# A change to a kernel

A Trainium2 kernel in raw Bass. Each change is traced through the code before it is run; then its result is given, and at the end why.

## The inputs

From the reference program:

~~~python
D_MODEL = 1024
BATCH = 1
SEQ = 512
DEPTH = 2
DEC_BATCH = 8
DEC_SEQ = 1
PAST_LEN = 2048
PAGE_SIZE = 128
N_A_LAYERS = DEPTH // 2
N_B_LAYERS = DEPTH - N_A_LAYERS
GROUP_CH = 16
N_GROUPS = D_MODEL // GROUP_CH
STATE_P = 64
DT_MIN = 0.001
DT_MAX = 0.1
N_HEADS = 16
HEAD_NOPE = 64
HEAD_ROPE = 32
HEAD_V = 64
KV_RANK = 256
Q_RANK = 384
ROPE_BASE = 10000.0
Q_BLOCK = 128
D_FF = 2816
FFN_RES = 0.5
EPS = 1e-6
NEG_BIG = -1e30
kernel_name = "yoco_s5_mla_macaron_step"
~~~

The reference program's inputs, by name, type and shape:

~~~text
x_prompt: float32 [1, 512, 1024]
x_sample: float32 [8, 1, 1024]
state_s5_re: float32 [1, 8, 64, 64]
state_s5_im: float32 [1, 8, 64, 64]
cache_ckv: float32 [160, 128, 256]
cache_kpe: float32 [160, 128, 32]
page_table: int32 [8, 16]
ffn_norm: float32 [2, 2, 1024]
ffn_w_gate: float32 [2, 2, 1024, 2816]
ffn_w_up: float32 [2, 2, 1024, 2816]
ffn_w_down: float32 [2, 2, 2816, 1024]
mix_norm: float32 [2, 1024]
s5_a_re: float32 [1, 64, 64]
s5_a_im: float32 [1, 64, 64]
s5_log_dt: float32 [1, 64]
s5_b_re: float32 [1, 64, 64, 16]
s5_b_im: float32 [1, 64, 64, 16]
s5_c_re: float32 [1, 64, 16, 64]
s5_c_im: float32 [1, 64, 16, 64]
s5_d: float32 [1, 1024]
s5_w_glu_v: float32 [1, 1024, 1024]
s5_w_glu_g: float32 [1, 1024, 1024]
mla_w_dq: float32 [1, 1024, 384]
mla_q_norm: float32 [1, 384]
mla_w_uq: float32 [1, 384, 16, 96]
mla_qn_norm: float32 [1, 64]
mla_qr_norm: float32 [1, 32]
mla_w_o: float32 [1, 1024, 1024]
kv_in_norm: float32 [1024]
kv_w_dkv: float32 [1024, 288]
kv_c_norm: float32 [256]
kv_kpe_norm: float32 [32]
kv_w_uk: float32 [256, 16, 64]
kv_w_uv: float32 [256, 16, 64]
~~~

## The kernel

This version passes the check below. Parts that the changes do not touch are left out, as marked.

~~~python
import math
from contextlib import ExitStack
import numpy as np
import concourse.bass as bass
from concourse import mybir
F32 = mybir.dt.float32
F32R = mybir.dt.float32r
I32 = mybir.dt.int32
BF16 = mybir.dt.bfloat16
ALU = mybir.AluOpType
ACT = mybir.ActivationFunctionType
AX = mybir.AxisListType
P = 128
D = 1024
KD = D // P
SEQ = 512
NB = 8
TOK = SEQ + NB
QTR = TOK // 4
HALF = TOK // 2
FF = 2816
NF = FF // P
HF = NF // 2
# ... lines 24 to 26 left out
NS = 64
L = 8
NCH = SEQ // L
NBK = 8
SCAN_T = 4
QP = 4
NPAIR = NG // 2
# ... lines 34 to 36 left out
DQ = DN + DR
# ... lines 38 to 41 left out
QT = QR // P
# ... lines 43 to 64 left out
C_E4 = C_S32 + HP
C_COLS = C_E4 + NQ
C_GRP, C_ALL = C_COLS, C_COLS + D
S_STEPS = (3, 2, 1, 0)
T_STEPS = ((0, (0,)), (512, (1,)), (896, (2, 3)))
Q_POS = (0, 2, 1, 3)
NQT = 3 * NH // 4
Q_ORDER = [NH // 2 + g for g in range(NH // 4)] + list(range(NH // 2))
# ... lines 73 to 78 stand in the diff
PI_IN = 3.1415925
def constants():
    c = np.zeros((P, C_ALL), np.float32)
    c[:, C_ID:C_ID + P] = np.eye(P)
    q = np.arange(P)
    c[:, C_MASK:C_MASK + P] = np.where(q[None, :] <= q[:, None], 0.0, NEG)
    for m in range(P):
        lo = m % DR < DR // 2
# ... lines 87 to 89 left out
    pos = np.concatenate([np.arange(SEQ), np.full(NB, PAST)]).astype(np.float32)
# ... lines 91 to 116 left out
def plan():
    s = Slots()
    def ffn(name):
        for _ in range(2 * NF):
# ... lines 121 to 141 left out
class Chain:
    def __init__(self, eng, sem):
        self.eng, self.sem, self.n = eng, sem, 0
    def __call__(self, ins):
        self.n = self.n + 1
        ins.then_inc(self.sem, 1)
        self.eng.wait_ge(self.sem, self.n)
def yoco_step(nc, inp, out):
    slots = plan()
    total = len(slots.nk)
    at = slots.at
    ctx = ExitStack()
    with ctx:
        def take(scope, *tensors):
            return [scope.enter_context(nc.sbuf_tensor(*t)) for t in tensors]
        def sem(name):
# ... lines 158 to 165 stand in the diff
            ("tb", [P, 2, TOK], F32), ("cst", [P, C_COLS], F32), ("gain", [P, G_ROWS], F32),
            ("cT", [P, RT, TOK], F32), ("kpT", [P, TOK], F32), ("ones", [P, P], F32), ("epsc", [P, 1], F32),
            ("sd", [P, 2 * QTR], F32), ("rstd", [P, QTR], F32), ("rstc", [P, 2 * QTR], F32), ("rbc", [P, TOK], F32))
        raw = take(ctx, *[(f"raw{j}", [P, HF * P], F32) for j in range(2)])
        wh = take(ctx, *[(f"wh{j}", [P, HF * P], F32R) for j in range(2)])
        wl = take(ctx, *[(f"wl{j}", [P, HF * P], F32R) for j in range(2)])
        lpw, fcm, lst, pt = take(ctx, ("lpw", [NG, 2, L, NS], F32), ("fcm", [NG, 2, NS], F32),
                                 ("lst", [P, 2, 4, NPAIR], F32), ("pt", [1, NB * NPG], I32))
        with ExitStack() as s:
            xin, xsin, grow = take(s, ("xin", [P, 4, D], F32), ("xsin", [NB, D], F32),
                                        ("grow", [P, P], F32))
        with ExitStack() as s:
            hh, hl = take(s, ("hh", [P, NF, TOK], F32R), ("hl", [P, NF, TOK], F32R))
        with ExitStack() as s:
            u, xs, bz, cz, s0, sn, lpz, fz = take(
                s, ("u", [P, KD, TOK], F32), ("xs", [P, 2, NPAIR, NCH + 1], F32), ("bz", [P, KD, 2, NS], F32),
                ("cz", [P, 2, KD, NS], F32), ("s0", [P, 2, NPAIR, NB], F32), ("sn", [P, 2, NPAIR, NB], F32),
                ("lpz", [P, 2, 2, L * NS], F32), ("fz", [P, 2, 2 * NS], F32))
            with ExitStack() as a:
                bnat, be, bp, wb, pr = take(
                    a, ("bnat", [P, 2, NPAIR, GC], F32), ("be", [P, 2, KD, P], F32), ("bp", [P, L, 2, NS], F32),
                    ("wb", [P, 2, L, 2, P], F32), ("pr", [P, 2, L * NS], F32))
            with ExitStack() as c:
                cp, ct, bt, kt, cpt = take(
                    c, ("cp", [P, 2, 2, L * NS], F32), ("ct", [P, 2, L + 1, 2, P], F32), ("bt", [P, 2, 2, P], F32),
                    ("kt", [P, L, P], F32), ("cpt", [P, 2, L * NS], F32))
        with ExitStack() as s:
            kpad, ckf, kpf, kw, cko, cks = take(s, ("kpad", [P, 35, TOK], F32), ("ckf", [P, RT, TOK], F32),
                                                ("kpf", [P, TOK], F32), ("kw", [P, RT + 1, TOK], F32),
                                                ("cko", [P, 4, R + DR], F32), ("cks", [NB, R + DR], F32))
        with ExitStack() as s:
            qlat, qpe, snew = take(s, ("qlat", [P, RT, NB, HP], F32), ("qpe", [P, NB, 4, HP], F32),
                                   ("snew", [NB, NB, HP], F32))
            with ExitStack() as m:
                qq, chh, chl, _ = take(m, ("qq", [P, NQT, TOK], F32), ("chh", [P, RT, TOK], F32R),
                                       ("chl", [P, RT, TOK], F32R), ("after_ch", [P, AFTER_CH], F32))
                with ExitStack() as a:
                    cqf, cqh, cql, qsq, uk, ukT = take(
                        a, ("cqf", [P, QT, TOK], F32), ("cqh", [P, QT, TOK], F32R), ("cql", [P, QT, TOK], F32R),
                        ("qsq", [P, 2, TOK], F32), ("uk", [P, RT, NH * DN], F32), ("ukT", [P, NH // 2, RT, P], F32))
                with ExitStack() as a:
                    qs, kk, vv, pp, pT, maskb, identb, mx, nm, sm, rs = take(
                        a, ("qs", [DQ, 4, SEQ], F32), ("kk", [DQ, 4, SEQ], F32), ("vv", [P, 2, 4, 2 * P], F32), ("pp", [P, 2, 10 * P], F32),
                        ("pT", [P, 2, 10 * P], F32), ("maskb", [P, P], BF16), ("identb", [P, P], BF16),
                        ("mx", [P, 2, 4, 2], F32), ("nm", [P, 2, 4, 2], F32), ("sm", [P, 2, 4, 2], F32), ("rs", [P, 2, 4, 2], F32))
            with ExitStack() as m:
                cb0, kb0, cb1, kb1 = take(m, ("cb0", [P, NPG, R], F32), ("kb0", [P, NPG, DR], F32),
                                          ("cb1", [P, NPG, R], F32), ("kb1", [P, NPG, DR], F32))
                cbT, cb2, kb2, mb, nmb, lb, ob, mrow, lrow, grow1, nrow, trow, own_s, own_w = take(
# ... lines 215 to 219 left out
        ps = ctx.enter_context(nc.psum_tensor("ps", [P, 8, 512], F32))
        xsm = tb[:, 0, 0:2 * NPAIR * NB].rearrange("p (r n b) -> p r n b", r=2, n=NPAIR)
# ... lines 222 to 227 left out
        cpd = rbc[:, 0:L * NS]
# ... lines 229 to 235 left out
        cosT, sinT = cst[:, C_COS:C_COS + TOK], cst[:, C_SIN:C_SIN + TOK]
        w_in = [sem("w_in0"), sem("w_in1")]
        w_hi, w_lo, w_used = sem("w_hi"), sem("w_lo"), sem("w_used")
        x_in = [sem(f"x_in{j}") for j in range(5)]
        c_in, g_in, p_in, g_zero, filled = sem("c_in"), sem("g_in"), sem("p_in"), sem("g_zero"), sem("filled")
        id_in, gf_in, x_free = sem("ident_in"), sem("ffn_gain_in"), sem("x_free")
        g_tr, g_rdy, x_tr, x_upd, sq_rdy, ss_done = (sem(n) for n in ("g_tr", "g_rdy", "x_tr", "x_upd", "sq_rdy", "ss_done"))
# ... lines 243 to 249 stand in the diff
        s_in, s_tr, s_u, s_z, s_be, s_mu, s_e, s_ev, s_bb, s_bp, s_wb, s_x, s_xe = (sem("s5_" + n) for n in (
            "in", "tr", "u", "zero", "be", "mu", "lam", "lam_sb", "bb", "bp", "wb", "x", "x_sb"))
        s_sn, s_cp, s_ctp, s_ct, s_kp, s_k, s_yp, s_y1, s_y2, s_y3, s_y4 = (sem("s5_" + n) for n in (
            "sample", "cp", "ct_ps", "ct", "k_ps", "k", "y_ps", "y", "y_sq", "y_arg", "y_sig"))
        s_fp, s_fe, s_fo = sem("s5_fin_ps"), sem("s5_fin"), sem("s5_fin_out")
        k_ev, k_n, k_rot, k_rdy, k_ch, k_cl, k_op, k_oe, k_out = (sem("kv_" + n) for n in (
            "copied", "norm", "rot", "rdy", "hi", "lo", "out_ps", "out_sb", "out"))
        q_c, q_p, q_ev, q_ss, q_sd, q_rs, q_rb, q_n, q_rot, q_rdy = (sem("q_" + n) for n in (
            "down", "tile", "copied", "ss", "std", "rstd", "rb", "norm", "rot", "rdy"))
        l_in, l_tr, l_ev, l_q, l_qe, l_pe, l_s, l_rdy = (sem("lat_" + n) for n in (
            "in", "tr", "ev", "q", "q_sb", "qpe", "snew", "rdy"))
        a_k, a_ke, a_v, a_ve, a_mk, a_s, a_m, a_e, a_p, a_t, a_te, a_to, a_o, a_oh, a_ol, a_kp = (sem("att_" + n) for n in (
            "k", "k_sb", "v", "v_sb", "mask", "s", "max", "exp", "p", "tr", "tr_a", "tr_d", "o", "oh", "ol", "kpe"))
        a_qs = [sem("att_qs0"), sem("att_qs1")]
        d_in, d_kin = [sem(f"dec_in{j}") for j in range(3)], [sem(f"dec_kin{j}") for j in range(3)]
        d_uv, d_pt, d_t, d_ta, d_td, d_s, d_m, d_e, d_pt2, d_pe, d_o, d_oe, d_rt, d_w, d_we, d_ws, d_wp, d_l, d_fin, d_of, d_oh, d_ol = (
            sem("dec_" + n) for n in ("uv", "pt", "tr", "tr_a", "tr_d", "s", "max", "exp", "p_tr", "p_sb", "o", "o_sb", "rows",
                                      "logw", "w", "w_norm", "w_ps", "lat_ps", "fin", "of", "oh", "ol"))
        y_tr, y_sb, y_out = sem("y_tr"), sem("y_sb"), sem("y_out")
        UPD = {"load": 0, "ffn00": 8, "glu": 16, "ffn01": 24, "ffn10": 32, "wo": 40, "ffn11": 48}
        SQ = {"load": 0, "ffn00": 8, "glu": 16, "ffn01": 24, "c": 32, "kp": 34, "ffn10": 35, "dq": 43, "wo": 46}
        HID = {"ffn00": 0, "ffn01": NF, "ffn10": 2 * NF, "ffn11": 3 * NF}
        NORM = {"ffn00": 1, "s5": 2, "ffn01": 3, "kv": 4, "ckv": 5, "mla": 6, "dq": 7, "ffn11": 8}
        GEN = {"ffn00": 0, "glu": 8, "ffn01": 16, "kv": 24, "ffn10": 32, "mla": 40, "ffn11": XQ + QT}
# ... lines 274 to 283 left out
        def banks(b, rows=P):
            return ps[0:rows, b:b + 2, 0:HALF]
# ... lines 286 to 293 left out
        HALVES, SPLIT = pieces([(0, HALF), (HALF, TOK)]), pieces([(0, SEQ), (SEQ, TOK)])
        def query_cols(par):
            def part(first, width, at_):
                def of_(buf, as_read=False):
                    rows = buf[par][:, 0:QT * 4 * DQ].rearrange("p (k m) -> p k m", k=QT)
                    if as_read:
                        return rows.rearrange("p k (h d) -> p k h d", d=DQ)[:, :, :, first:first + width]
                    return rows[:, :, at_:at_ + 4 * width].rearrange("p k (h d) -> p k h d", d=width)
                return of_
            def rotary(b):
                def of_(buf, as_read=False):
                    rows = buf[par][:, 0:QT * 4 * DQ].rearrange("p (k m) -> p k m", k=QT)
                    if as_read:
                        return rows.rearrange("p k (a b d) -> p k a b d", a=2, b=2)[:, :, :, b, DN:DQ]
                    return rows[:, :, 4 * DN + 2 * b * DR:4 * DN + 2 * (b + 1) * DR].rearrange("p k (a d) -> p k a d", a=2)
                return of_
            return part(0, DN, 0), rotary(0), rotary(1)
        def page_loader(eng, arrived, ckv, kpe):
# ... lines 312 to 320 left out
            def pages(b):
# ... lines 322 to 325 left out
                elif b == 1:
                    eng.wait_ge(a_ve, NH // 2)
                elif b == 2:
# ... lines 329 to 345 left out
        def chunk_scan(own, tt, tmp, lo, hi, done=None):
            n = hi - lo
            blk = xs[:, :, lo:hi, 1:NCH + 1].rearrange("p r n (b m) -> p r n b m", m=NBK)
            nb = NCH // NBK
# ... lines 350 to 369 left out
        def _(sp):
# ... lines 371 to 432 left out
            sp.wait_ge(w_used, DQ0)
# ... lines 434 to 447 left out
            def query_rows(i):
                for h in range(2):
                    sp.dma_start(qs[0:DN, 2 * (i % 2) + h, :], qq[DN * h:DN * h + DN, i, 0:SEQ]).then_inc(a_qs[i % 2], 16)
                    r0 = DN * h + DR * (i % 2)
                    sp.dma_start(qs[DN:DQ, 2 * (i % 2) + h, :], qq[r0:r0 + DR, NH // 2 + i // 2, 0:SEQ]).then_inc(a_qs[i % 2], 16)
            pages = page_loader(sp, d_in, range(SP_PG), range(SP_PG - 1))
            sp.wait_ge(q_ss, NQT)
            for j in range(4):
                sp.dma_start(kk[DN:DQ, j, :], kpT[DN:DQ, 0:SEQ]).then_inc(a_kp, 16)
# ... lines 457 to 486 left out
        def _(act):
# ... lines 488 to 497 left out
            def hi(n, par_, width=None):
# ... lines 499 to 502 left out
                if n >= 2:
                    act.wait_ge(w_used, n - 1)
                run(wh[par_][:, 0:size], raw[par_][:, 0:size], ACT.Copy).then_inc(w_hi, 1)
            def his(n, width=None):
                hi(n, n % 2, width)
            def his_q(n):
                act.wait_ge(w_in[n % 2], slots.arrived(n))
                act.wait_ge(w_used, n - 1)
# ... lines 511 to 513 left out
            def hi_loop(n0, i, step, size):
                par_ = n0 % 2
                act.wait_ge(w_in[par_], i * (8 * step) + slots.arrived(n0))
                act.wait_ge(w_used, i * step + (n0 - 1))
                run(wh[par_][:, 0:size], raw[par_][:, 0:size], ACT.Copy).then_inc(w_hi, 1)
# ... lines 519 to 526 left out
            def high(name, k):
                g = GAIN[name]
                run(xh[:, k, :], x[:, k, :], ACT.Copy, scale=gain[:, g + k:g + k + 1]).then_inc(xh_rdy, 1)
# ... lines 530 to 543 left out
            def ffn(name):
                b, F, U, S = at[name], HID[name], UPD[name], SQ.get(name)
                bd = b + 2 * NF
# ... lines 547 to 555 left out
                def hidden(f, j, hi2, hi3, prev=None):
# ... lines 557 to 563 left out
                    run(hh[:, bass.ds(f, 1), :].rearrange("p a t -> p (a t)"), ta[:, j, :], ACT.Copy).then_inc(f_hi, 1)
# ... lines 565 to 573 left out
                with act.Fori(i0, NF // 2 - 1) as i:
                    for j in range(2):
                        hidden(i * 2 + j, j, lambda: hi_loop(b + 2 * j + 2, i, 4, KD * P), lambda: hi_loop(b + 2 * j + 3, i, 4, KD * P))
                for f in (NF - 2, NF - 1):
# ... lines 578 to 608 left out
            def kv_out():
                act.wait_ge(k_op, 1)
                run(cko[:, :, 0:R], ps[:, 6:8, :].rearrange("p b (t r) -> p (b t) r", t=2), ACT.Copy)
                run(cko[:, :, R:R + DR], ps[:, 4, 0:4 * DR].rearrange("p (t r) -> p t r", t=4), ACT.Copy)
                run(cks[:, :], ps[0:NB, 5, 0:R + DR], ACT.Copy).then_inc(k_oe, 1)
            ffn("ffn00")
            g0 = at["glu"]
            act.wait_ge(s_tr, 1)
# ... lines 617 to 625 stand in the diff
                    act.wait_ge(s_bp, t - 1)
                run(lpz[:, t % 2, :, :], ps[:, 4:6, :], ACT.Copy)
                run(fz[:, t % 2, :], ps[:, 6, 0:2 * NS], ACT.Copy).then_inc(s_z, 1)
                act.wait_ge(s_bp, t + 1)
                if t >= 2:
                    act.wait_ge(s_x, t - 1)
                for h in range(2):
                    last = run(wb[:, t % 2, :, :, h * NS:h * NS + NS], bp[:, :, :, :], ACT.Copy, scale=cst[:, C_PAR + h:C_PAR + h + 1])
# ... lines 634 to 638 left out
            run(sq[:, 0, 0:4 * P], ps[:, 6, :], ACT.Copy)
            run(sq[0:2 * NPAIR, 1, 0:P], ps[0:2 * NPAIR, 7, 0:P], ACT.Copy).then_inc(s_fe, 1)
# ... lines 641 to 645 left out
            def powers(t):
# ... lines 647 to 650 left out
                run(lpz[:, t % 2, :, :], ps[:, 3:5, :], ACT.Copy).then_inc(s_z, 1)
            def out_matrices(t):
# ... lines 653 to 655 left out
                src = ps[0:NS, 3:8, :].rearrange("p b (k q h c) -> p (b k) q h c", k=4, q=QP, h=2)
                for h in range(2):
                    rows = slice(NS * h, NS * h + NS)
                    dst = ct[rows, t % 2].rearrange("p j r (q h c) -> p (j r) q h c", q=QP, h=2)
                    for r in range(2):
                        run(dst[:, r:2 * L + 2:2, :, h, :], src[:, r:2 * L + 2:2, :, h, :], ACT.Copy, scale=-1.0 if r else 1.0)
                    last = run(bt[rows, t % 2].rearrange("p r (q h c) -> p r q h c", q=QP, h=2)[:, :, :, h, :],
                               src[:, 2 * L + 2:2 * L + 4, :, h, :], ACT.Copy)
                last.then_inc(s_ct, 1)
            act.wait_ge(s_cz, 1)
# ... lines 666 to 668 left out
            for t in range(KD):
# ... lines 670 to 678 left out
                run(xh[:, t, :], sq[:, t % 2, 0:TOK], ACT.Copy).then_inc(xh_rdy, 1)
            act.dma_start(cst[:, C_COS:C_ST], inp["consts"][:, C_COS:C_ST]).then_inc(t_in, 16)
            his(g0 + 1)
            his(g0 + 2)
            for d in range(KD):
# ... lines 684 to 687 left out
                act.wait_ge(w_used, g0 + 2 * d + 2)
# ... lines 689 to 701 left out
            act.wait_ge(w_used, KV + 3)
# ... lines 703 to 715 left out
            for k in range(QT):
                act.wait_ge(xn_rdy, XN["dq"] + k + 1)
                run(cqh[:, k, :], ta[:, k % 2, :], ACT.Copy).then_inc(xh_rdy, 1)
            for k in range(RT):
                run(chh[:, k, :], cT[:, k, :], ACT.Copy).then_inc(k_ch, 1)
            for i in range(NQT):
                g, m = divmod(i, 3)
                if m == 2:
                    act.wait_ge(w_used, UQ0 + g + 1)
# ... lines 725 to 737 left out
            for i in range(NH // 2):
                act.wait_ge(l_tr, i + 1)
                run(ukT[:, i, :, :], ps[:, i % 2, 0:RT * P].rearrange("p (t m) -> p t m", t=RT), ACT.Copy).then_inc(l_ev, 1)
            act.wait_ge(l_q, 1)
            act.wait_ge(m_zero, 1)
# ... lines 743 to 747 left out
            run(snew[:, :, :], ps[0:NB, 3, 0:NB * HP].rearrange("p (b h) -> p b h", b=NB), ACT.Copy).then_inc(l_rdy, 1)
            run(identb[:, :], ident, ACT.Copy)
            run(maskb[:, :], cst[:, C_MASK:C_MASK + P], ACT.Copy).then_inc(a_mk, 1)
# ... lines 751 to 764 left out
            def probs(i, f):
# ... lines 766 to 771 left out
                run(pT[:, h, c:c + w], ps[:, 4 + f % 2, 0:w], ACT.Copy).then_inc(a_te, 1)
            def weighted(i):
                act.wait_ge(a_o, i + 1)
                run(xh[:, i, 0:SEQ], ps[:, 6, :], ACT.Copy).then_inc(a_oh, 1)
# ... lines 776 to 780 left out
            def turned(b, q):
# ... lines 782 to 785 left out
                if q < 8:
                    run(cbT[:, q // 4, (q % 4) * 512:(q % 4) * 512 + 512], src, ACT.Copy).then_inc(d_ta, 1)
                else:
                    run(kbT[:, :, :], src.rearrange("p (g k) -> p g k", g=4), ACT.Copy).then_inc(d_ta, 1)
# ... lines 790 to 814 left out
            for b in range(NB):
# ... lines 816 to 825 left out
                run(ob[:, b, :], ps[:, 5 + b % 2, 0:R], ACT.Copy).then_inc(d_oe, 1)
# ... lines 827 to 830 left out
            run(xh[:, :, SEQ:TOK], of[:, :, :], ACT.Copy).then_inc(d_oh, 1)
# ... lines 832 to 841 left out
        def _(dve):
            own = Chain(dve, dch)
            V = nc.vector
            tt, stt, ts, copy = V.tensor_tensor, V.scalar_tensor_tensor, V.tensor_scalar, V.tensor_copy
# ... lines 846 to 875 left out
            for k in range(KD):
                dve.wait_ge(x_tr, k + 2)
                copy(x[:, k, 0:SEQ], ps[:, (2, 3, 6, 7)[k % 4], :]).then_inc(x_upd, 1)
                if k == 1:
                    dve.wait_ge(g_tr, 1)
                    copy(gain[:, 0:32], ps[:, 0, 0:32]).then_inc(g_rdy, 1)
# ... lines 882 to 910 left out
            own(copy(gain[:, 32:G_ROWS], ps[:, 5, 32:G_ROWS]))
            def ffn(name):
                b, F, U = at[name], HID[name], UPD[name]
                bd = b + 2 * NF
# ... lines 915 to 918 left out
                def hidden(f, j, lo2, lo3, mid=None, late=None):
                    n = f * 2 + b
                    dve.wait_ge(w_used, n + 1)
# ... lines 922 to 925 left out
                    dve.wait_ge(w_used, n + 2)
# ... lines 927 to 948 left out
                with dve.Fori(i0, NF // 2 - 1) as i:
                    for j in range(2):
                        hidden(i * 2 + j, j, lambda: lo_loop(b + 2 * j + 2, i, 4, KD * P), lambda: lo_loop(b + 2 * j + 3, i, 4, KD * P))
                for f in (NF - 2, NF - 1):
                    hidden_at(f)
                def update(d, n, j):
                    xd = x[:, bass.ds(d, 1), :].rearrange("p a (h t) -> p (a h) t", h=2)
                    dve.wait_ge(w_used, n + 1)
                    stt(xd, banks(2 * j), 0.5, xd, ALU.mult, ALU.add).then_inc(x_upd, 1)
                def result(d, j):
# ... lines 959 to 961 left out
                    copy(yo[:, :, bass.ds(d * P, P)], ps[:, 4 + 2 * j, :].rearrange("p (t m) -> p t m", t=4))
                    copy(yso[:, bass.ds(d * P, P)], ps[0:NB, 5 + 2 * j, 0:P]).then_inc(y_sb, 1)
# ... lines 964 to 986 left out
            def kv_rope():
                dve.wait_ge(k_n, 1)
                dve.wait_ge(t_in, 16)
# ... lines 990 to 996 left out
            for k in range(KD):
                g_ = gain[:, GAIN["s5"] + k:GAIN["s5"] + k + 1]
                stt(u[:, k, 0:SEQ].rearrange("p (i c) -> p i c", i=L), x[:, k, 0:SEQ].rearrange("p (c i) -> p i c", i=L), g_,
                    ps[:, 6, :].rearrange("p (c i) -> p i c", i=L), ALU.mult, ALU.mult)
                stt(u[:, k, SEQ:TOK], x[:, k, SEQ:TOK], g_, ps[:, 7, 0:NB], ALU.mult, ALU.mult).then_inc(s_u, 1)
            dve.wait_ge(pe_p, 1)
            for w in range(2):
                for h in range(2):
                    for c, r, sign in ((0, 0, 1.0), (1, 1, 1.0), (2, 1, -1.0), (3, 0, 1.0)):
# ... lines 1006 to 1023 stand in the diff
                    dve.wait_ge(s_wb, t)
                b_ps = ps[:, 6, P:2 * P].rearrange("p (r s) -> p r s", r=2)
                def f_(r):
                    return fz[:, t % 2, r * NS:r * NS + NS].unsqueeze(1).to_broadcast([P, 2, NS])
                q0, q1 = (pr[:, r, 0:2 * NS].rearrange("p (r s) -> p r s", r=2) for r in range(2))
                tt(q0, f_(0), b_ps, ALU.mult)
                last = tt(q1, f_(1), b_ps, ALU.mult)
# ... lines 1031 to 1033 left out
                own(tt(bz[:, t, 1, :], q0[:, 1, :], q1[:, 0, :], ALU.add))
                copy(bp[:, 0, :, :], bz[:, t, :, :])
                p0, p1 = (pr[:, r, 0:(L - 1) * NS].rearrange("p (j s) -> p j s", s=NS) for r in range(2))
                for r in range(2):
                    lam = [lpz[:, t % 2, i, 0:(L - 1) * NS].rearrange("p (j s) -> p j s", s=NS) for i in range(2)]
                    tt(p0, lam[0], bz[:, t, r:r + 1, :].to_broadcast([P, L - 1, NS]), ALU.mult)
                    own(tt(p1, lam[1], bz[:, t, 1 - r:2 - r, :].to_broadcast([P, L - 1, NS]), ALU.mult))
                    last = tt(bp[:, 1:L, r, :], p0, p1, ALU.add if r else ALU.subtract)
# ... lines 1042 to 1049 stand in the diff
            def kernel_taps(t):
                dve.wait_ge(s_kp, t + 1)
                tt(kt[:, :, :], ps[:, 5:7, :].rearrange("p b (k m) -> p (b k) m", k=4),
                   cst[:, C_BD:C_BD + P].unsqueeze(1).to_broadcast([P, L, P]), ALU.mult).then_inc(s_k, 1)
            def powers_im(t):
                dve.wait_ge(s_z, KD + t + 1)
                if t >= 1:
                    dve.wait_ge(s_cpi, t)
# ... lines 1058 to 1061 left out
                tt(cpw, lre, cz[:, 1, t:t + 1, :].to_broadcast([P, L, NS]), ALU.mult)
                own(tt(tmp, lim, cz[:, 0, t:t + 1, :].to_broadcast([P, L, NS]), ALU.mult))
# ... lines 1064 to 1067 left out
            for t in range(KD):
# ... lines 1069 to 1071 left out
                stt(ta[:, j, 0:SEQ], u[:, t, 0:SEQ], g_, ps[:, j, :], ALU.mult, ALU.add)
                stt(ta[:, j, SEQ:TOK], u[:, t, SEQ:TOK], g_, ps[:, 2, NB * t:NB * t + NB], ALU.mult, ALU.add).then_inc(s_y1, 1)
# ... lines 1074 to 1083 left out
                tt(sq[:, j, 0:SEQ].rearrange("p (c i) -> p i c", i=L), ta[:, j, 0:SEQ].rearrange("p (i c) -> p i c", i=L),
                   tb[:, j, 0:SEQ].rearrange("p (i c) -> p i c", i=L), ALU.mult)
                tt(sq[:, j, SEQ:TOK], ta[:, j, SEQ:TOK], tb[:, j, SEQ:TOK], ALU.mult).then_inc(xn_rdy, 1)
# ... lines 1087 to 1110 left out
            for k in range(RT):
                dve.wait_ge(w_used, KV + k + 1)
# ... lines 1113 to 1116 left out
            dve.wait_ge(w_used, KV + 3)
# ... lines 1118 to 1122 left out
            for k in range(QT - 1):
                dve.wait_ge(w_used, DQ0 + k + 1)
                tt(halves(cqf[:, k, :]), banks(2 * k), halves(rbc[:, :]), ALU.mult)
            los_q(UQ0)
            dve.wait_ge(w_used, UQ0)
# ... lines 1128 to 1145 left out
            for g in range(NH // 4):
                if g + 2 < NH // 4:
                    los_q(UQ0 + g + 2)
                elif g + 2 == NH // 4:
# ... lines 1150 to 1167 left out
            dve.wait_ge(m_zero, 1)
# ... lines 1169 to 1173 left out
            def values(q, part):
                if part:
                    dve.wait_ge(w_used, PR0 + q + 1)
# ... lines 1177 to 1180 left out
                copy(vv[:, q % 2, 2 * part:2 * part + 2, :], ps[:, 7, :].rearrange("p (t m) -> p t m", t=2)).then_inc(a_ve, 1)
# ... lines 1182 to 1197 left out
            def probs(i, f):
# ... lines 1199 to 1204 left out
                copy(pT[:, h, c:c + w], ps[:, 4 + f % 2, 0:w]).then_inc(a_to, 1)
            def weighted(i):
                dve.wait_ge(a_oh, i + 1)
                tt(xl[:, i, 0:SEQ], ps[:, 6, :], xh[:, i, 0:SEQ], ALU.subtract).then_inc(a_ol, 1)
# ... lines 1209 to 1216 left out
            def turned(b, q):
# ... lines 1218 to 1220 left out
                copy(cbT[:, q // 4, (q % 4) * 512:(q % 4) * 512 + 512], ps[:, (0, 1, 7)[(b * 9 + q) % 3], :]).then_inc(d_td, 1)
# ... lines 1222 to 1250 left out
            for b in range(NB):
# ... lines 1252 to 1260 left out
                copy(pbT[:, :, :], ps[:, 4, :].rearrange("p (m q) -> p m q", m=NQ)).then_inc(d_pe, 1)
# ... lines 1262 to 1296 left out
            dve.wait_ge(d_o2, 1)
# ... lines 1298 to 1302 left out
            tt(xl[:, :, SEQ:TOK], of[:, :, :], xh[:, :, SEQ:TOK], ALU.subtract).then_inc(d_ol, 1)
            for d in range(KD):
# ... lines 1305 to 1310 left out
                dve.wait_ge(w_used, WO0 + d + 1)
# ... lines 1312 to 1316 left out
        def _(pe):
            mm = nc.tensor.matmul
            def product(n, par_, nk, srcs, bank, width=P, ready=None, first=True, last=True, free=False, each=None):
# ... lines 1320 to 1334 left out
                got.then_inc(w_used, 1)
# ... lines 1336 to 1368 left out
            def ffn(name):
                b, F, U, S, G = at[name], HID[name], UPD[name], SQ.get(name), GEN[name]
# ... lines 1371 to 1389 left out
                else:
# ... lines 1391 to 1395 left out
                    else:
                        pe.wait_ge(x_upd, {"ffn01": UPD["glu"], "ffn11": UPD["wo"]}[name] + KD - 1)
                        product(b, b % 2, KD, X, 0, ready=(xl_rdy, G))
# ... lines 1399 to 1406 left out
                with pe.Fori(1, NF // 2) as i:
                    for j in range(2):
                        hidden(i * 2 + j, i * 4 + (b + 2 * j))
                def down(d, n, j, prev=None):
                    if isinstance(d, int) and d == 0:
                        pe.wait_ge(f_lo, F + HF)
                        pe.wait_ge(f_g, F + NF)
                    if isinstance(d, int) and d == 1:
                        pe.wait_ge(f_u, F + NF)
# ... lines 1416 to 1418 left out
                    if isinstance(d, int) and d == 0:
                        pe.wait_ge(f_lo, F + NF)
# ... lines 1421 to 1423 left out
                def result(d):
# ... lines 1425 to 1429 left out
                    turn(ps[0:NB, 5 + 2 * (d % 2), 0:P], x[:, d, SEQ:TOK]).then_inc(y_tr, 1)
# ... lines 1431 to 1451 left out
            def kv_rotate():
                pe.wait_ge(k_n, 1)
                for half in range(2):
                    got = mm(ps[:, 4 + half, 0:HALF], cst[:, C_ROT:C_ROT + P], kw[:, 0, half * HALF:half * HALF + HALF], start=True, stop=True)
                got.then_inc(k_rot, 1)
            def kv_turn():
# ... lines 1458 to 1461 left out
                for r in range(RT):
                    turn(ps[0:NB, 5, r * P:r * P + P], cT[:, r, SEQ:TOK])
                for t in range(4):
                    turn(ps[:, 4, t * DR:t * DR + DR], kpT[0:DR, t * P:t * P + P], DR)
                turn(ps[0:NB, 5, R:R + DR], kpT[0:DR, SEQ:TOK], DR).then_inc(k_op, 1)
# ... lines 1467 to 1474 left out
            def powers_in(t):
# ... lines 1476 to 1478 left out
                else:
                    pe.wait_ge(s_be, 1)
                    pe.wait_ge(s_u, KD)
                for r in range(2):
                    mm(ps[:, 4 + r, :], group_rows(t), lpw[:, r, :, :].rearrange("p j s -> p (j s)"), start=True, stop=True)
                mm(ps[:, 6, 0:P], group_rows(t), fcm[:, :, :].rearrange("p r s -> p (r s)"), start=True, stop=True, skip_group_check=True)
                for r in range(2):
                    got = mm(ps[:, 6, P + NS * r:P + NS * r + NS], be[:, r, t, :], cst[:, C_ST:C_ST + NS],
                             start=True, stop=True, skip_group_check=True)
                got.then_inc(s_e, 1)
            pe.wait_ge(s_lam, 1)
            for w, j in enumerate((0, L - 1)):
                for r in range(2):
                    got = turn(ps[0:NS, 3, (2 * w + r) * NG:(2 * w + r) * NG + NG], lpw[:, r, j, :], NG)
            got.then_inc(pe_p, 1)
            powers_in(0)
            for t in range(KD):
# ... lines 1496 to 1515 stand in the diff
                for j in range(2):
                    turn(ps[:, 6, (2 * r + j) * P:(2 * r + j) * P + P], sn[:, r, 16 * j:16 * j + 16, :].rearrange("p n b -> p (n b)"))
            turn(ps[0:2 * NPAIR, 7, 0:P], xs[:, :, :, NCH].rearrange("p r n -> p (r n)")).then_inc(s_fp, 1)
            def powers_out(t):
                if t == 0:
                    pe.wait_ge(s_xe, KD)
                for r in range(2):
                    got = mm(ps[:, 3 + r, :], group_rows(t), lpw[:, r, :, :].rearrange("p j s -> p (j s)"), start=True, stop=True)
                got.then_inc(s_e, 1)
            def turn_out(t):
# ... lines 1526 to 1532 left out
                for k in range(2 * L + 4):
# ... lines 1534 to 1536 left out
                    elif j <= L:
# ... lines 1538 to 1542 left out
            def taps(t):
                pe.wait_ge(s_ct, t + 1)
                for b in range(2):
                    for r in range(2):
                        got = mm(ps[:, 5 + b, :], bt[:, t % 2, r, :], ct[:, t % 2, 4 * b:4 * b + 4, r, :], start=r == 0, stop=r == 1)
# ... lines 1548 to 1553 left out
            for t in range(KD):
                if t >= 2:
                    pe.wait_ge(s_y1, t - 1)
                for i in range(L):
                    for r in range(2):
                        for q in range(QP):
                            mm(ps[32 * q:32 * q + 32, t % 2, i * NCH:i * NCH + NCH], ct[:, t % 2, i + 1, r, 32 * q:32 * q + 32],
                               xs[:, r, QP * t + q, 0:NCH], start=i == 0 and r == 0, stop=False, skip_group_check=True)
# ... lines 1562 to 1564 left out
                for j in range(L):
                    mm(ps[:, t % 2, j * NCH:SEQ], kt[:, j, :], u[:, t, 0:(L - j) * NCH], start=False, stop=j == L - 1, skip_group_check=True)
                if t >= 1:
                    pe.wait_ge(s_y1, t)
                for q in range(QP):
                    for r in range(2):
                        got = mm(ps[32 * q:32 * q + 32, 2, NB * t:NB * t + NB], ct[:, t % 2, 0, r, 32 * q:32 * q + 32],
                                 sn[:, r, QP * t + q, :], start=r == 0, stop=r == 1, skip_group_check=True)
# ... lines 1573 to 1605 left out
            def query(i):
# ... lines 1607 to 1621 left out
                got.then_inc(w_used if m == 2 else q_p, 1)
# ... lines 1623 to 1694 left out
            def values(q, part):
# ... lines 1696 to 1699 left out
                for t in range(2):
                    rows = slice((2 * part + t) * P, (2 * part + t + 1) * P)
# ... lines 1702 to 1706 left out
                    if part == 1 and t == 1:
                        got.then_inc(w_used, 1)
# ... lines 1709 to 1808 left out
            for b in range(NB):
# ... lines 1810 to 1814 left out
                for r in range(RT):
                    for c in range(NQ):
                        mm(ps[HP * c:HP * c + HP, 2 + j, :], qlat[:, r, b, :], cbT[:, r, KB * c:KB * c + KB],
                           start=r == 0, stop=False, skip_group_check=True)
                for s_ in range(4):
                    for c in range(NQ):
                        got = mm(ps[HP * c:HP * c + HP, 2 + j, s_ * P:s_ * P + P], qpe[:, b, s_, :], kbT[:, c, :],
                                 start=False, stop=True, skip_group_check=True)
# ... lines 1823 to 1838 left out
                elif b == 1:
                    pe.wait_ge(a_ol, NH // 2)
                for m in range(NQ):
                    for c in range(NQ):
                        got = mm(ps[HP * c:HP * c + HP, 5 + j, 0:R], pbT[:, m, HP * c:HP * c + HP], cb[b % 3][:, 4 * c + m, :],
                                 start=m == 0, stop=m == NQ - 1, skip_group_check=True)
# ... lines 1845 to 1849 left out
            mm(ps[:, 3, 0:NB * HP], ones[0:NB, :], own_w[:, :, :].rearrange("p b h -> p (b h)"), start=True, stop=True)
# ... lines 1851 to 1853 left out
            for r in range(RT):
                for b in range(NB):
                    got = mm(ps[:, 5 + r, b * HP:b * HP + HP], ob[:, b, r * P:r * P + P], wsel[:, b, :],
                             start=True, stop=True, skip_group_check=True)
# ... lines 1858 to 1860 left out
            for i in range(NH // 2):
                for r in range(RT):
                    got = mm(ps[:, 0, 16 * i:16 * i + 16], uv[:, r, i * P:i * P + P], olat[:, r, :, 2 * i:2 * i + 2],
                             start=r == 0, stop=r == RT - 1, skip_group_check=True)
            got.then_inc(d_o2, 1)
# ... lines 1866 to 1875 left out
        def _(pool):
            own = Chain(pool, gch)
            G = nc.gpsimd
            G.memset(grow[:, :], 0.0).then_inc(g_zero, 1)
            G.memset(ones[:, :], 1.0).then_inc(filled, 1)
            G.memset(epsc[:, :], EPS).then_inc(filled, 1)
            pool.wait_ge(g_zero, 1)
            rows = [(0, 32, inp["ffn_norm"].rearrange("l s (k p) -> (l s k) p", p=P)),
# ... lines 1884 to 1888 left out
            for r0, n, src in rows:
# ... lines 1890 to 1896 left out
            T = G.tensor_tensor
# ... lines 1898 to 1909 left out
            own(T(fcm[:, 1, :], prm(21), prm(7), ALU.mult))
            m = 1
            while m < L:
                t0, t1 = (prm(j, m).rearrange("p (k s) -> p k s", k=m) for j in (8, 12))
                for r in range(2):
                    by = [lpw[:, i, m - 1:m, :].to_broadcast([NG, m, NS]) for i in (r, 1 - r)]
                    own(T(t0, lpw[:, 0, 0:m, :], by[0], ALU.mult))
                    own(T(t1, lpw[:, 1, 0:m, :], by[1], ALU.mult))
# ... lines 1918 to 1927 stand in the diff
            for r in range(2):
                for h in range(2):
                    rows = slice(NS * h, NS * h + NS)
                    own(G.tensor_copy(be[rows, r, :, :].rearrange("p t (q h c) -> p (t q) h c", q=QP, h=2)[:, :, h, :], bnat[rows, r, :, :]))
            G.memset(xs[:, :, :, 0:1], 0.0).then_inc(s_be, 1)
            pool.wait_ge(s_be, 1)
            gtmp = bnat[:, :, :, :].rearrange("p r n c -> p r (n c)")
            pool.wait_ge(pe_p, 2)
            own(G.tensor_copy(mu[:, 0, :, :], lst[:, 1, :, :]))
            m = 1
            while m < NBK:
# ... lines 1939 to 1942 left out
                G.tensor_scalar(mu[:, m:2 * m, 2, :], mu[:, m:2 * m, 1, :], -1.0, None, ALU.mult)
                last = G.tensor_copy(mu[:, m:2 * m, 3, :], mu[:, m:2 * m, 0, :])
# ... lines 1945 to 1949 left out
            pool.wait_ge(s_xe, SCAN_T)
            chunk_scan(own, T, gtmp, 0, QP * SCAN_T)
            pool.wait_ge(s_xe, KD)
# ... lines 1953 to 1959 left out
            T(sn[:, :, :, :], sn[:, :, :, :], xsm[:, :, :, :], ALU.add).then_inc(s_sn, 1)
            pool.wait_ge(s_sn, 2)
            G.memset(ct[:, :, :, :, :], 0.0)
            G.memset(bt[:, :, :, :], 0.0).then_inc(s_cz, 1)
            for t in range(KD):
# ... lines 1965 to 1968 left out
                for i in range(2):
                    last = G.tensor_tensor(tmp[:, i], lam[:, i], cz[:, i, t:t + 1, :].to_broadcast([P, L, NS]), ALU.mult)
                own(last)
                last = G.tensor_tensor(cp[:, t % 2, 0, :], cpt[:, 0, :], cpt[:, 1, :], ALU.subtract)
# ... lines 1973 to 1980 left out
            G.memset(qlat[:, :, :, :], 0.0)
            G.memset(qpe[:, :, :, :], 0.0).then_inc(m_zero, 1)
# ... lines 1983 to 1990 left out
OUTS = [(1, SEQ, D), (NB, 1, D), (1, 1, NG, NS), (1, 1, NG, NS), (1, NB, NG, NS), (1, NB, NG, NS),
        (1, SEQ, R), (1, SEQ, DR), (NB, 1, R), (NB, 1, DR)]
def kernel(**inputs):
# ... lines 1994 to 1998 left out
    inp = {name: nc.dram_tensor(name, a.shape, mybir.dt.from_np(a.dtype), kind="ExternalInput").ap()
# ... lines 2000 to 2004 left out
~~~

## The check

Each version is built for the chip and then run in the instruction-level simulator with its race detector on. The run must end, and the outputs must be finite and agree with the reference within bounds. A version can fail by a data race, a semaphore race, a deadlock, NaN or inf, wrong values, a read of memory that it has not written, or a refusal by the build. The simulator fills memory that was never written with NaN and refuses most reads of bytes that still belong to an earlier tile.

## Change 1, to the kernel above

~~~diff
--- before.py
+++ after.py
@@ -73,6 +73,7 @@
 NSS = len(S_STEPS)
 AFTER_CH = 2 * NPG * (R + DR) - (NQT + 2 * RT) * TOK
 XQ = 48
+XW = NCH + NB
 INV2PI = 1.0 / (2.0 * math.pi)
 MAGIC = 12582912.0
 TWO_PI = (6.28125, 0.0019350051879882812, 3.01991598e-07)
@@ -158,8 +159,6 @@
             return ctx.enter_context(nc.semaphore(name))
         with ExitStack() as end:
             yo, yso = take(end, ("yo", [P, 4, D], F32), ("yso", [NB, D], F32))
-        with ExitStack() as s:
-            ue, use = take(s, ("ue", [P, 2, L, QP, NCH], F32), ("use", [P, 2, QP, NB], F32))
         xh, xl = take(ctx, ("xh", [P, KD, TOK], F32R), ("xl", [P, KD, TOK], F32R))
         x, sq, ta, tb, cst, gain, cT, kpT, ones, epsc, sd, rstd, rstc, rbc = take(
             ctx, ("x", [P, KD, TOK], F32), ("sq", [P, 2, TOK], F32), ("ta", [P, 2, TOK], F32),
@@ -243,7 +242,7 @@
         std_rdy, rstd_rdy, rb_rdy = sem("std_rdy"), sem("rstd_rdy"), sem("rb_rdy")
         xn_rdy, xh_rdy, xl_rdy = sem("xn_rdy"), sem("xh_rdy"), sem("xl_rdy")
         f_sig, f_g, f_u, f_t, f_h, f_hi, f_lo, g_sig = (sem(n) for n in ("f_sig", "f_g", "f_u", "f_t", "f_h", "f_hi", "f_lo", "g_sig"))
-        m_zero, d_o2, t_in, s_cz, s_ue, s_uz = sem("mla_zero"), sem("dec_o_head"), sem("trig_in"), sem("s5_ct_zero"), sem("s5_u_blocks"), sem("s5_u_zero")
+        m_zero, d_o2, t_in, s_cz = sem("mla_zero"), sem("dec_o_head"), sem("trig_in"), sem("s5_ct_zero")
         s_cpi, s_lam = sem("s5_cp_im"), sem("s5_lam_done")
         dch, ach, gch = sem("dch"), sem("ach"), sem("gch")
         pa, pd, pe_p = sem("par_act"), sem("par_dve"), sem("par_pe")
@@ -617,9 +616,9 @@
             run(s0[:, :, :, :], ps[:, 0, :].rearrange("p (r b n) -> p r n b", r=2, b=NB), ACT.Copy).then_inc(s_ev, 1)
             def chunk_inputs(t):
                 act.wait_ge(s_x, t + 1)
-                x_ps = ps[:, 2 * (t % 2):2 * (t % 2) + 2, :]
-                run(xs[:, :, QP * t:QP * t + QP, 1:NCH + 1], x_ps[:, :, 0:QP * NCH].rearrange("p r (q c) -> p r q c", q=QP), ACT.Copy)
-                run(xsm[:, :, QP * t:QP * t + QP, :], x_ps[:, :, QP * NCH:QP * (NCH + NB)].rearrange("p r (q c) -> p r q c", q=QP), ACT.Copy).then_inc(s_xe, 1)
+                x_ps = ps[:, 0:QP, 0:2 * XW].rearrange("p q (r w) -> p r q w", r=2)
+                run(xs[:, :, QP * t:QP * t + QP, 1:NCH + 1], x_ps[:, :, :, 0:NCH], ACT.Copy)
+                run(xsm[:, :, QP * t:QP * t + QP, :], x_ps[:, :, :, NCH:XW], ACT.Copy).then_inc(s_xe, 1)
             for t in range(KD):
                 act.wait_ge(s_e, t + 1)
                 if t >= 2:
@@ -1006,18 +1005,6 @@
                         first = (2 * w + r) * NG + h
                         last = ts(lst[NS * h:NS * h + NS, w, c, :], ps[0:NS, 3, first:first + NG - 1:2], sign, None, ALU.mult)
             last.then_inc(pe_p, 1)
-            def blocks(t):
-                if t >= 2:
-                    dve.wait_ge(s_x, t - 1)
-                for q in range(QP):
-                    rows = slice(32 * q, 32 * q + 32)
-                    copy(ue[rows, t % 2, :, q, :], u[rows, t, 0:SEQ].rearrange("p (i c) -> p i c", i=L))
-                    last = copy(use[rows, t % 2, q, :], u[rows, t, SEQ:TOK])
-                last.then_inc(s_ue, 1)
-            dve.wait_ge(s_u, KD)
-            dve.wait_ge(s_uz, 1)
-            blocks(0)
-            blocks(1)
             for t in range(KD):
                 dve.wait_ge(s_z, t + 1)
                 if t >= 1:
@@ -1042,8 +1029,6 @@
                     if r == 0:
                         own(last)
                 last.then_inc(s_bp, 1)
-                if 1 <= t < KD - 1:
-                    blocks(t + 1)
             dve.wait_ge(s_mu, 1)
             dve.wait_ge(s_xe, KD)
             chunk_scan(own, tt, pr, QP * SCAN_T, NPAIR, s_sn)
@@ -1496,20 +1481,23 @@
                 if t + 1 < KD:
                     powers_in(t + 1)
                 pe.wait_ge(s_wb, t + 1)
-                pe.wait_ge(s_ue, t + 1)
                 if t == 1:
                     pe.wait_ge(pe_p, 2)
-                if t >= 2:
-                    pe.wait_ge(s_xe, t - 1)
-                elif t == 0:
+                if t >= 1:
+                    pe.wait_ge(s_xe, t)
+                else:
                     pe.wait_ge(s_ev, 1)
                 for r in range(2):
-                    x_ps = ps[:, 2 * (t % 2) + r, :]
+                    c = r * XW
                     for i in range(L):
-                        mm(x_ps[:, 0:QP * NCH], wb[:, t % 2, L - 1 - i, r, :], ue[:, t % 2, i, :, :].rearrange("p q c -> p (q c)"),
-                           start=i == 0, stop=i == L - 1, skip_group_check=True)
-                    got = mm(x_ps[:, QP * NCH:QP * (NCH + NB)], wb[:, t % 2, 0, r, :], use[:, t % 2, :, :].rearrange("p q c -> p (q c)"),
-                             start=True, stop=True, skip_group_check=True)
+                        for q in range(QP):
+                            rows = slice(32 * q, 32 * q + 32)
+                            mm(ps[:, q, c:c + NCH], wb[rows, t % 2, L - 1 - i, r, :], u[rows, t, i * NCH:(i + 1) * NCH],
+                               start=i == 0, stop=i == L - 1, skip_group_check=True)
+                    for q in range(QP):
+                        rows = slice(32 * q, 32 * q + 32)
+                        got = mm(ps[:, q, c + NCH:c + XW], wb[rows, t % 2, 0, r, :], u[rows, t, SEQ:TOK],
+                                 start=True, stop=True, skip_group_check=True)
                 got.then_inc(s_x, 1)
             pe.wait_ge(s_sn, 2)
             for r in range(2):
@@ -1918,10 +1906,6 @@
                     own(T(lpw[:, r, m:2 * m, :], t0, t1, ALU.add if r else ALU.subtract))
                 m = 2 * m
             G.memset(prm(12), 0.0).then_inc(s_lam, 1)
-            pool.wait_ge(w_used, 2 * NF)
-            G.memset(ue[:, :, :, :, :], 0.0)
-            G.memset(use[:, :, :, :], 0.0).then_inc(s_uz, 1)
-            pool.wait_ge(s_uz, 1)
             pool.wait_ge(x_upd, UPD["ffn00"] + KD)
             own(G.memset(be[:, :, :, :], 0.0))
             pool.wait_ge(s_in, 128)
~~~

### Trace

1. Hunks in order.
- `XW = NCH + NB` = 64 + 8 = 72.
- `ue`, `use` removed from SBUF.
- Semaphores `s_ue`, `s_uz` removed.
- ACT `chunk_inputs`: reads `ps[:, 0:QP, 0:2 * XW]`, banks 0 to 3, columns 0:144, for every t, instead of banks 2(t%2) and 2(t%2)+1.
- DVE: `blocks`, its calls, and the waits `s_u >= KD`, `s_uz >= 1`, `s_x >= t - 1` removed.
- PE: wait on `s_ue` removed; `s_xe` wait becomes `>= t` for t >= 1; matmuls take 32-row slices of `wb` and `u` and write bank q, columns `c:c + XW`.
- Pool: wait `w_used >= 2 * NF`, two memsets and the `s_uz` wait removed.

2. Is the arithmetic the same? Old: `copy(ue[rows, t % 2, :, q, :], u[rows, t, 0:SEQ]...)` into a zeroed `ue`, so column block q held `u` only on rows 32q:32q+32. The K=128 product gave for block q the sum over those 32 rows of `wb[rows]` times `u[rows, t, i*64:(i+1)*64]`. New: `mm(ps[:, q, c:c + NCH], wb[rows, t % 2, L - 1 - i, r, :], u[rows, t, i * NCH:(i + 1) * NCH]` is that sum directly. The view `"p (i c) -> p i c"` with i=8 gives index i*64+c, matching `i * NCH`. The sample term `wb[rows, t % 2, 0, r, :]` with `u[rows, t, SEQ:TOK]` matches the old `use`. Same products.

3. Output layout. r=0 writes columns 0:64 and 64:72; r=1 writes 72:136 and 136:144. ACT views `"p q (r w) -> p r q w"` with w=72: `[..., 0:NCH]` is [128, 2, 4, 64], the shape of `xs[:, :, QP * t:QP * t + QP, 1:NCH + 1]`; `[..., NCH:XW]` is [128, 2, 4, 8], the shape of the `xsm` slice. At t=7 the pair range is 28:32 and NPAIR is 32 (64 groups over 2). The old read already spanned two banks with three free dims; the step of 512 fp32 for q stays in the partition and fits the pattern. All 144 columns of all four banks on 128 partitions (M=128) are written before the read.

4. Written-bits. The Trainium skill, "PSUM — Partial Sum Buffer", states that a start matmul clears the bits, not the data, of the whole bank on the quadrants written, and that matmuls complete in program order. Per bank q the order is: i=0 start at 0:64, i=1..7 accumulate, sample start at 64:72 after the group is finished, then r=1 start at 72:136, accumulate, sample start at 136:144. Each q has its own bank, so interleaving over q clears no open group. Finished data survive the clears. Closed.

5. Row tiles and operand legality. `wb[rows]` and `u[rows]` both start at partition 0, 32, 64 or 96, with K=32, M=128, N=64 or 8, output from partition 0. The Trainium skill, "TensorE: Matmul & The Clock Gate", allows tile positions at 0/32/64/96 with the row taken from the operands' start partition, and measures four K=32 row tiles. Both operands are fp32 SBUF. Different row tiles of one tiling mode must not write one bank and quadrant together: row tile q writes only bank q inside the loop. Neighbours on PE: `powers_in(t + 1)` writes banks 4, 5, 6 at row tile 0, none of 0 to 3. After the loop the turns write banks 6 and 7 behind `s_sn >= 2`. Later full-array writes to banks 0, 1, 2 in the y loop follow `powers_out(0)`, which waits `s_xe >= KD`. Whether the builder accepts start partition 96 for a row tile is not shown in printed lines; column slices at `32 * q` up to 96 are printed, and the skill permits the row form.

6. Banks 0 to 3 across trips. t=0: `pe.wait_ge(s_ev, 1)` covers ACT's read of bank 0 into `s0`. t=1: waits `s_xe >= 1`, the second copy of `chunk_inputs(0)`. t=4: `s_xe >= 4`. t=7: `s_xe >= 7`. The increment sits on the second copy, as in the old code; ACT's queue is strict FIFO per the PSUM page. ACT reads after `s_x >= t + 1`, incremented by the last matmul; "TensorE: Matmul & The Clock Gate" states that a single increment on the last tile's matmul is sound since matmuls end in order.

7. Bank 3 at t=0. This is the new exposure. PE turns `lpw` into `ps[0:NS, 3, ...]` and does `got.then_inc(pe_p, 1)`. DVE waits `pe_p >= 1`, reads `ps[0:NS, 3, first:...]` with sixteen `ts`, then `last.then_inc(pe_p, 1)` makes 2. The old code first wrote bank 3 at t=1, hence `if t == 1: pe.wait_ge(pe_p, 2)`. The new code writes `ps[:, 3, 0:144]` at t=0, and the wait stays at t == 1. The bytes overlap: `first` runs over columns 0:256. Does another chain order the DVE reads before the t=0 matmuls? PE waits `s_wb >= 1`. ACT increments `s_wb` after `act.wait_ge(s_bp, t + 1)`. `s_bp` is incremented on completion of the last `tt(bp[:, 1:L, r, :]...)` in the DVE loop, which follows the `ts` reads in DVE program order, with `own(...)` waits between them: DVE itself waits on `dch` for later instructions to complete before issuing that last op. The DVE queue is strict FIFO, and an increment on a later engine instruction fires at its completion. So `ts` reads precede `s_bp = 1`, which precedes `s_wb = 1`, which precedes the bank 3 write. The `then_inc(s_wb)` line itself falls in lines 634 to 638, left out; `last = run(wb...)` just before it points to it.

8. Bank 2 at t=0. Old code first wrote it at t=1. Earlier users are the FFN `banks(2 * j)` read by DVE in `update`, before the DVE S5 code, so the same `s_bp` chain covers them. ACT readers come before its `wb` copies in its FIFO. Closed by `s_wb`.

9. Deadlock from the tighter wait. PE at t=1 needs `s_xe >= 1`, so ACT must run `chunk_inputs(0)` without needing `s_x >= 2`. The call site is left out (634 to 638). The printed ACT waits at trip t are `s_e >= t + 1`, `s_bp >= t - 1` (t >= 2), `s_bp >= t + 1`, `s_x >= t - 1` (t >= 2). If `chunk_inputs(t - 1)` ends trip t: ACT trip 1 needs `s_x >= 1` (PE trip 0 done), gives `s_xe = 1`; PE trip 1 issued `powers_in(2)` first and proceeds, giving `s_x = 2`; ACT trip 2 needs `s_e >= 3`, already given. Take a lag of two trips: `chunk_inputs(0)` in ACT trip 2 needs `s_e >= 3` from `powers_in(2)`, issued before the wait, and `s_x >= 1`, so even that lag moves.

10. Removed waits. PE now reads `u` directly: `powers_in` carries `pe.wait_ge(s_u, KD)` in its else branch, taken with `powers_in(0)` before the loop. DVE lost `s_u >= KD`; the printed lines of its loop that raises `s_bp` do not read `u`. Pool lost `w_used >= 2 * NF`; the next line `pool.wait_ge(x_upd, UPD["ffn00"] + KD)` is a later event and guards `be`. `ue` sat in a closed scope before `xh`, sharing addresses with later tensors; removing it removes an alias and moves no live tensor.

11. Weighing. No fault is certain. The riskiest new access is the t=0 write of bank 3 against DVE's `ts` reads, where `pe_p >= 2` is waited only at t == 1; `pe.wait_ge(s_wb, t + 1)` closes it through `s_bp`. Remaining risk is a reported race there or a refusal of the row tile at partition 96. The forecast is a pass.

Verdict before the run: it passes the check (chance of passing: 66 in 100).

### Result

The version passed the check. It also gave the right result on a Trainium2 chip.

## Why change 1 passed

A near version failed with a data race:

~~~text
PsumBankConflict: PSUM bank conflict (core 0): PE WRITE(ps) and the earlier Activation READ(ps) both use PSUM bank 0, partitions 0-31, and nothing orders them: the earlier instruction is Activation instruction #154 and engine PE is only synchronized with Activation instructions through #152.
Prior Instruction I-2006 : ACT Activation out=[dt.float32@tb_set:[[1040, 128], [256, 2], [1, 32]]] in=[dt.float32@ps_set+64:[[4096, 128], [72, 2], [512, 4], [1, 8]], 0, 1, 0] func=ActivationFunctionType.Copy  update:S[s5_x_sb]++1
[cut]
~~~

From that version to this one:

~~~diff
--- before.py
+++ after.py
@@ -617,5 +617,5 @@
             def chunk_inputs(t):
                 act.wait_ge(s_x, t + 1)
-                x_ps = ps[:, 0:QP, 2 * (t % 2) * XW:2 * (t % 2 + 1) * XW].rearrange("p q (r w) -> p r q w", r=2)
+                x_ps = ps[:, 0:QP, 0:2 * XW].rearrange("p q (r w) -> p r q w", r=2)
                 run(xs[:, :, QP * t:QP * t + QP, 1:NCH + 1], x_ps[:, :, :, 0:NCH], ACT.Copy)
                 run(xsm[:, :, QP * t:QP * t + QP, :], x_ps[:, :, :, NCH:XW], ACT.Copy).then_inc(s_xe, 1)
@@ -1484,10 +1484,10 @@
                 if t == 1:
                     pe.wait_ge(pe_p, 2)
-                if t >= 2:
-                    pe.wait_ge(s_xe, t - 1)
-                elif t == 0:
+                if t >= 1:
+                    pe.wait_ge(s_xe, t)
+                else:
                     pe.wait_ge(s_ev, 1)
                 for r in range(2):
-                    c = (2 * (t % 2) + r) * XW
+                    c = r * XW
                     for i in range(L):
                         for q in range(QP):
~~~

The change puts row tile q in bank q, `mm(ps[:, q, c:c + NCH], ...)`, so every trip writes banks 0 to 3 and the old alternation of banks by `t % 2` is gone. What keeps it right is `pe.wait_ge(s_xe, t)` for t >= 1: trip t starts only after the last copy of `chunk_inputs(t - 1)` has completed.

The near version kept `pe.wait_ge(s_xe, t - 1)` and double-buffered by columns, `c = (2 * (t % 2) + r) * XW`: 0:144 on even trips, 144:288 on odd ones. The message names I-2006, the `xsm` copy (offset 64, steps 72 and 512, raising `s5_x_sb`), that of `chunk_inputs(0)`, since its output starts at `tb_set` with no offset, unordered against a PE write to bank 0. The PE instruction is cut from the message, but it belongs to trip 1: the copy waits on `s_x >= 1` for trip 0, trip 2 waits `s_xe >= 1`, and trip 1 had no `s_xe` wait because the wait began at t >= 2. The Trainium skill, "PSUM — Partial Sum Buffer", gives the rule: two engines on one bank and quadrant collide even at disjoint columns, so guarding goes by bank, not by address; the message agrees. The near version on a chip: not run. The older kernel was safe with `t - 1` because consecutive trips used different banks.

The second exposure, bank 3 written at t=0 while `pe_p >= 2` is waited at t == 1, drew no report in the passing run; the chain that the printed lines point to is `pe.wait_ge(s_wb, t + 1)` through `s_bp`, with the `s_wb` increment itself left out.

The trace in hindsight. The forecast was right. Step 6 decided it with `s_xe >= t` per trip, and step 7 closed bank 3. Step 6 did not say that disjoint columns would not have replaced that wait. The numbers recount correctly. One wording in step 5 is loose: it calls the y-loop writes to banks 0, 1, 2 full-array, while the printed writes to bank 2 are column slices, `ps[32 * q:32 * q + 32, 2, ...]`. Steps 7 and 9 rested on left-out lines (the `s_wb` increment, the call of `chunk_inputs`), step 10 on the unprinted condition in `powers_in`, step 3 on NG = 64. The result settles that the build accepts a row tile at partition 96, that no deadlock arises, and that no conflict is reported on bank 3.

To carry over. When a change makes consecutive trips write the same PSUM banks, check that the PE wait covers the previous trip's last read of those banks; alternating columns inside one bank and quadrant is not double buffering.
